# A change to a kernel

A Trainium2 kernel in Tile. Each change is traced through the code before it is run; then its result is given, and at the end why.

## The inputs

From the reference program:

~~~python
D_MODEL = 2048
BATCH = 1
SEQ = 256
DEPTH = 2
N_MIXERS = 2
N_LAYERS_A = (DEPTH + N_MIXERS - 1) // N_MIXERS
N_LAYERS_B = DEPTH // N_MIXERS
CHUNK = 64
EPS = 1e-6
A_HEADS = 8
A_DV = D_MODEL // A_HEADS
A_DK = A_DV // 2
A_QK = A_HEADS * A_DK
A_V = A_HEADS * A_DV
A_IN = 2 * A_QK + 2 * A_V + 4 * A_HEADS
B_EXPAND = 128
B_HEADS = D_MODEL // B_EXPAND
B_DK = B_EXPAND
B_DV = D_MODEL // B_HEADS
B_F = B_HEADS * B_DK
B_V = B_HEADS * B_DV
B_IN = 3 * B_F + 2 * B_V
D_FF = 5504
CONV_W = 3
kernel_name = "hybrid_mlstm_hgrn2_convglu_encoder"
_drawn_inputs = setup_inputs
def setup_inputs(seed: int = 0) -> dict:
    key = jax.random.key(seed)
    ks = jax.random.split(key, 20)
    f32 = jnp.float32
    nrm = lambda k, shape, scale: jax.random.normal(k, shape, f32) * scale
    i_bias = -3.0 + 0.1 * jax.random.normal(ks[0], (N_LAYERS_A, 2, A_HEADS), f32)
    f_bias = jnp.linspace(3.0, 6.0, A_HEADS, dtype=f32) + 0.1 * jax.random.normal(ks[1], (N_LAYERS_A, 2, A_HEADS), f32)
    b_gate = jnp.stack([i_bias[:, 0], f_bias[:, 0], i_bias[:, 1], f_bias[:, 1]], axis=1).reshape(N_LAYERS_A, 4 * A_HEADS)
    return {
        "x": jax.random.normal(ks[2], (BATCH, SEQ, D_MODEL), f32),
        "norm_mix_g": 1.0 + nrm(ks[3], (DEPTH, D_MODEL), 0.02),
        "norm_ffn_g": 1.0 + nrm(ks[4], (DEPTH, D_MODEL), 0.02),
        "mlstm_w_in": nrm(ks[5], (N_LAYERS_A, D_MODEL, A_IN), D_MODEL ** -0.5),
        "mlstm_b_gate": b_gate,
        "mlstm_head_g": 1.0 + nrm(ks[6], (N_LAYERS_A, A_V), 0.02),
        "mlstm_w_out": nrm(ks[7], (N_LAYERS_A, A_V, D_MODEL), A_V ** -0.5),
        "hgrn_w_in": nrm(ks[8], (N_LAYERS_B, D_MODEL, B_IN), D_MODEL ** -0.5),
        "hgrn_lb": nrm(ks[9], (DEPTH, B_F), 0.5),
        "hgrn_head_g": 1.0 + nrm(ks[10], (N_LAYERS_B, B_V), 0.02),
        "hgrn_w_out": nrm(ks[11], (N_LAYERS_B, B_V, D_MODEL), B_V ** -0.5),
        "ffn_w_up": nrm(ks[12], (DEPTH, D_MODEL, 2 * D_FF), D_MODEL ** -0.5),
        "ffn_conv_w": nrm(ks[13], (DEPTH, CONV_W, D_FF), CONV_W ** -0.5),
        "ffn_conv_b": nrm(ks[14], (DEPTH, D_FF), 0.02),
        "ffn_w_down": nrm(ks[15], (DEPTH, D_FF, D_MODEL), D_FF ** -0.5),
        "final_g": 1.0 + nrm(ks[16], (D_MODEL,), 0.02),
    }
def setup_inputs(seed=0):
    import zlib
    import numpy as np
    out = dict(_drawn_inputs(seed))
    spreads = {}
    factors = {'mlstm_head_g': 3.77,
     'hgrn_head_g': 21.318,
     'ffn_conv_b': 3.556,
     'final_g': 8.444,
     'norm_ffn_g': 3.522}
    for name, (base, spread) in spreads.items():
        noise = np.random.default_rng([zlib.crc32(name.encode()), seed]).standard_normal(out[name].shape)
        drawn = base * np.exp(spread * noise) if base else spread * noise
        out[name] = __import__('jax').numpy.asarray(drawn.astype(out[name].dtype))
    for name, factor in factors.items():
        out[name] = (out[name] * factor).astype(out[name].dtype)
    return out
~~~

## The kernel

This version passes the check below. Parts that the changes do not touch are left out, as marked.

~~~python
from contextlib import ExitStack
import numpy as np
import concourse.bass as bass
import concourse.tile as tile
from concourse import mybir
F32 = mybir.dt.float32
F32R = mybir.dt.float32r
I32 = mybir.dt.int32
AF = mybir.ActivationFunctionType
ALU = mybir.AluOpType
PSUM = bass.MemoryType.PSUM
P = 128
T = 256
D = 2048
KT = D // P
FT = 5504 // P
FA = 22
FB = FT - FA
AH = 8
BH = 16
EPS = 1e-6
QSCALE = 128 ** -0.5
BIG = 1.0e4
NEG = -3.0e38
_COLS = [
# ... lines 26 to 32 left out
NPP = _n
STEP = 1.9
SPREAD = 2.4
LOOK = 3
RAW = 3
WB = 4
MORE = 2
MIX = 5
LEAD = 48
TEMP = 3
GATES = 4 * AH
SEVEN = ((1, 2, 3, 4, 5, 6, 7, 8, 9), (1, 2, 3, 4, 5, 6, 7, 8)), ((1, 2, 3, 4, 5, 6, 7, 8, 9), (1, 2, 3, 4, 5, 6, 7, 8))
FLY = (2,), (5,), (2,), (5,)
FIRST = 6
SPLIT = (0, 2, 5), (0, 2, 5)
END = 3
SCRATCH = 4096
SEVEN_MIX = (2, 4, 6)
QUAD = 32
TMS = (0, 4, 8, 11, 15, 18, 21)
LEVELS = (1, 2, 4, 8, 16, 32, 64)
FINE = 5
C_ID, C_MF, C_MB, C_SUM, C_LV = 0, 128, 384, 640, 768
MASKS = C_LV - C_MF
NCST = C_LV + FINE * QUAD
def trunk_kernel(ctx, tc, xT, x_d, fg_d, pp_d, cst_d, w_gate, w_first, w_aq, w_ak, w_av, w_ao, w_aout, w_ao2,
# ... lines 59 to 61 left out
    keep = ctx.enter_context(tc.tile_pool(name="keep", bufs=1))
    wpool = ctx.enter_context(tc.tile_pool(name="wpool", bufs=1))
    ev = ctx.enter_context(tc.tile_pool(name="ev", bufs=1))
    psm = ctx.enter_context(tc.tile_pool(name="psm", bufs=4, space=PSUM))
    psa = ctx.enter_context(tc.tile_pool(name="psa", bufs=4, space=PSUM))
    pp = keep.tile([P, NPP], F32, name="pp")
    ident = keep.tile([P, P + 32], F32, name="ident")[:, 0:P]
    ones = keep.tile([P, T], F32, name="ones")
    pad = keep.tile([P, 8], F32, name="pad")
    hmx = keep.tile([P, 2], F32, name="mhalf")
    hm = keep.tile([P, 2, D], F32, name="hm")
    def col(name, i):
        o = OFF[name] + i
        return pp[:, o:o + 1]
    def aux(name):
        return psa.tile([P, 512], F32, tag="aux", name=name)
    class Side:
        def __init__(self):
            self.now, self.jobs = 0.0, []
        def push(self, gen):
            self.jobs.append([gen, self.now])
        def step(self, job):
            try:
                job[1] = self.now + (next(job[0]) or STEP)
            except StopIteration:
                self.jobs.remove(job)
        def tick(self, dt):
            self.now += dt
            for job in list(self.jobs):
                if job[1] <= self.now:
                    self.step(job)
        def until(self, ready):
            while not ready():
                assert self.jobs
                for job in list(self.jobs):
                    self.step(job)
        def drain(self):
            self.until(lambda: not self.jobs)
    side, held = Side(), []
    class Chunk:
        def __init__(self, kind, src, nk, x, done, before=None, last=False, swap=(), first=False, paced=False, fixed=False):
            self.last, self.swap, self.first, self.paced, self.fixed = last, swap, first, paced, fixed
            self.kind, self.src, self.nk, self.x, self.done, self.before = kind, src, nk, x, done, before
            self.width = {"fm": 256, "tm": 512, "st": 512}[kind]
    pin = tc.keep_in_program_order
    turns = dict(w=0, t=0)
    def load_raw(src, b0, b1, start=nc.sync.dma_start):
        raw = wpool.tile([P, 2048], F32, tag="raw", bufs=RAW, name="raw")
        start(raw[:, :b1 - b0], src[:, b0:b1])
        return raw
    def split_weights(chunks):
        def parts(r, m, pin=lambda ins: ins, more=None):
            where, bufs = wpool, WB
            if more is not None:
                turns["w"] += 1
                if turns["w"] % 3 == 0:
                    where, bufs = more, MORE
            wh, wl = (where.tile([P, 1024], F32R, tag=n, bufs=bufs, name=n) for n in ("wh", "wl"))
            pin(act.copy(wh[:, :m], r))
            pin(dve.tensor_tensor(wl[:, :m], r, wh[:, :m].bitcast(F32), ALU.subtract))
            return wh, wl
        first, loaded = chunks[0], []
        raws = first.load(loaded, chunks[1])
        for k in range(KT):
            for i in range(k, k + 2 if k else 1) if k % 2 == 0 else ():
                first.x(i, pin)
            wh, wl = parts(raws[k], 512, pin)
            if k == 1:
                first.x(1, pin)
            yield wh, wl, 1
        for ch in chunks[1:]:
# ... lines 133 to 136 left out
            for b0 in range(0, total, 2048):
                b1 = min(total, b0 + 2048)
                raw = loaded.pop(0) if loaded else load_raw(ch.src, b0, b1, late if ch.paced else nc.sync.dma_start)
                for c0 in range(0, b1 - b0, 1024):
                    m = min(1024, b1 - b0 - c0)
                    at = b0 + c0 if ch is chunks[1] else total
                    if at == 0:
                        first.gate()
                    if at < LOOK * 1024:
                        wh, wl = parts(raw[:, c0:c0 + m], m, pin)
                    elif ch is chunks[2] and b0 == c0 == 0:
                        wh, wl = parts(raw[:, c0:c0 + m], m, first.behind_v)
                    else:
# ... lines 150 to 153 left out
    def temporary(pool_, name):
        ff = pool_.name == "ff"
        return pool_.tile([P, 1536], F32, tag="avc" if ff else name, bufs=TEMP if ff else 2, name=name)
    def split_squares(ch, parts):
        units, raws, kept = (ch.nk + 1) // 2, {}, {}
        side.until(lambda: all(ch.waits))
        def raw(u):
            if u not in raws and u < units:
                n = 1536 if u in ch.stored else min(2048, 1024 * ch.nk - 2048 * u)
                raws[u] = load_raw(ch.src, 2048 * u, 2048 * u + n)
                if u in ch.stored:
                    kept[u] = temporary(ch.pool, "T")
                    nc.sync.dma_start(kept[u], ch.stored[u][:, 0:1536])
                    nc.sync.dma_start(raws[u][:, 1536:2048], ch.stored[u][:, 1536:2048])
            return raws.get(u)
        def combine(u):
            r, T = raw(u), temporary(ch.pool, "T")
            B11, B22, B21, B12 = (r[:, j * 512:(j + 1) * 512] for j in range(4))
            T2, T3, T4 = (T[:, j * 512:(j + 1) * 512] for j in range(3))
            for x, y, out in ((B12, B22, T3), (B12, B11, B12), (B22, B12, T2), (B21, T2, T4)):
                dve.tensor_tensor(out, x, y, ALU.subtract)
            kept[u] = T
        for u in range(units):
            r = raw(u)
            yield *parts(r[:, 0:1024], 1024, more=ch.pool), 1
            if u + 1 in ch.seven and u + 1 not in ch.stored:
                combine(u + 1)
            if u in ch.seven:
                yield *parts(kept[u][:, 0:1024], 1024, more=ch.pool), 1
            if 2 * u + 1 < ch.nk:
                yield *parts(r[:, 1024:2048], 1024, more=ch.pool), 1
            if u in ch.seven:
                yield *parts(kept[u][:, 1024:1536], 512, more=ch.pool), 1
    def banks():
        return [psm.tile([P, 512], F32, tag="mm", name="mm") for _ in range(2)]
    def squares_by_seven(ch, fetch, ready):
        P1, P6, P7, P5 = psm_ = banks() + banks()
        C11, C12, C21, C22 = psa_ = [aux("pc") for _ in range(4)]
        begun = set()
        held.append(ch)
        def product(ps, x, w, stop, pin=lambda ins: ins, bank=None):
            (xh, xl), (wh, wl) = x, w
            bank = bank or id(ps)
            for i, (a, b) in enumerate(((xh, wh), (xh, wl), (xl, wh))):
                pin(pe.matmul(ps, a, b, start=bank not in begun, stop=stop and i == 2))
                begun.add(bank)
        def half(x, t):
            return x[:, t * P:(t + 1) * P], x[:, T + t * P:T + (t + 1) * P]
        def block(p, i):
            return tuple(w[:, i * 512:(i + 1) * 512] for w in p)
        def ending(u0):
            while len(ready) < ch.nk - 2 * u0:
                fetch()
            for t in range(2):
                c, todo, left = (C11, C12, C21, C22)[2 * t:2 * t + 2], [], iter(ready)
                for k in range(2 * u0, ch.nk, 2):
                    p, x0 = next(left)[:2], half(ch.x(k), t)
                    todo += [(0, x0, block(p, 0))]
                    if k + 1 == ch.nk:
                        todo += [(1, x0, block(p, 1))]
                        break
                    q, x1 = next(left)[:2], half(ch.x(k + 1), t)
                    todo += [(1, x1, block(p, 1)), (0, x1, block(q, 0)), (1, x0, block(q, 1))]
                if t:
                    todo.sort(key=lambda o: o[0])
                end = [max(i for i, o in enumerate(todo) if o[0] == j) for j in range(2)]
                tail = [o for o in todo if o[0]] if t else []
                for i, (j, x, w) in enumerate(todo[:len(todo) - len(tail)]):
                    product(c[j], x, w, i == end[j], pin)
                if t:
                    rest, n = psm.tile([P, 512], F32, tag="mm", name="rest"), len(tail) - 1
                    for i, (_, x, w) in enumerate(tail):
                        product(c[1][:, 0:256], x, [v[:, 0:256] for v in w], i == n, pin, id(c[1]))
                    for i, (_, x, w) in enumerate(tail):
                        product(rest[:, 0:256], x, [v[:, 256:512] for v in w], i == n, pin, id(rest))
                    c = (*c, rest)
                ch.half(c, t)
        units, last = (ch.nk + 1) // 2, max(ch.seven)
        for u in range(units):
            if ch.last and u == units - END:
                ending(u)
                held.pop()
                return
# ... lines 237 to 239 left out
            if 2 * u + 1 == ch.nk:
                x = ch.x(2 * u)
                for ps, t, w in ((C11, 0, 0), (C12, 0, 1), (C21, 1, 0), (C22, 1, 1)):
                    product(ps, half(x, t), block(p[:2], w), True)
                side.tick(2.7)
                break
            x0, x1 = ch.x(2 * u), ch.x(2 * u + 1)
            A11, A21, A12, A22 = half(x0, 0), half(x0, 1), half(x1, 0), half(x1, 1)
            def products(*them):
                for ps, x, w in them:
                    product(ps, x, w, u == last and ps in psm_)
                    side.tick(0.65)
            def piece():
                fetch()
                q = ready.pop(0)[:2]
                return block(q, 0), block(q, 1)
            B11, B22 = block(p[:2], 0), block(p[:2], 1)
            if u in ch.seven:
                S1, S3, S2, S4 = ch.sums(u)
                products((P1, A11, B11), (C12, S4, B22))
# ... lines 260 to 280 left out
        def fetch():
            p = next(pieces, None)
            if p is not None:
                ready.append(p)
        for _ in range(LOOK):
            fetch()
        for ch in chunks:
# ... lines 288 to 328 left out
    def split(dst, src, gcol, pin=lambda ins: ins):
        pin(act.activation(dst[:, 0:T], src, AF.Copy, scale=gcol))
        pin(dve.scalar_tensor_tensor(dst[:, T:2 * T], src, gcol, dst[:, 0:T].bitcast(F32), ALU.mult, ALU.subtract))
    def fm_sum(mp, ps, dst):
        b = mp.tile([P, T], F32, tag="b", bufs=3, name="b")
        act.copy(b, ps[:, T:2 * T])
        dve.tensor_tensor(dst, ps[:, 0:T], b, ALU.add)
    def fm_scaled(mp, ps, R, dst, scale=None):
        fm_sum(mp, ps, dst)
        if scale is None:
            dve.tensor_tensor(dst, dst, R, ALU.mult)
        else:
            dve.scalar_tensor_tensor(dst, dst, scale, R, ALU.mult, ALU.mult)
    def late(dst, src):
        tc.keep_in_program_order(nc.sync.dma_start(dst, src))
    class Norm:
        def __init__(self, gname, goff):
            self.g, self.o = gname, goff
            self.xs, self.rc_, self.R_ = [None] * KT, None, None
        def take(self, k, src, g=None, *pin):
            self.xs[k] = keep.tile([P, 2 * T], F32R, tag=f"xt{k}", name=f"xt{k}")
            split(self.xs[k], src, col(self.g, self.o + k) if g is None else g, *pin)
        def squares(self, c, pin=lambda ins: ins):
            if c == 0:
                self.ss = ev.tile([P, 2, 4], F32, tag="ss8", bufs=2, name="ss8")
            cs = slice(512 * c, 512 * c + 512)
            for t in range(2):
                square(hm[:, t, cs], self.ss[:, t, c:c + 1], pin)
        def total(self, pin=lambda ins: ins):
            ss = self.ss
            pin(dve.tensor_tensor(ss[:, :, 0:2], ss[:, :, 0:2], ss[:, :, 2:4], ALU.add))
            pin(dve.tensor_tensor(ss[:, :, 0:1], ss[:, :, 0:1], ss[:, :, 1:2], ALU.add))
        def add(self, c):
            self.squares(c)
            side.push(self.turn(c))
        def turn(self, c):
# ... lines 365 to 367 left out
            for k0 in (4 * c, 4 * c + 2):
                pz = psm.tile([P, 512], F32, tag="mm", name="pz") if held else aux("pz")
# ... lines 370 to 380 left out
        def finish(self):
            sums = [self.ss[:, t, 0:1] for t in range(2)]
            rc = ev.tile([P, 2], F32, tag="rc", bufs=2, name="rc")
            for t in range(2):
                dve.tensor_scalar(rc[:, t:t + 1], sums[t], 1.0 / D, EPS, ALU.mult, ALU.add)
            pool.tensor_tensor(rc, rc, hmx, ALU.pow)
            self.rc_ = rc
        def spread(self):
            dg = ev.tile([P, T], F32, tag="dg", bufs=1, name="dg")
            for t in range(2):
                dve.tensor_scalar(dg[:, t * P:(t + 1) * P], ident, self.rc_[:, t:t + 1], None, ALU.mult)
            pr = aux("pr")
            for t in range(2):
                pe.matmul(pr[:, t * P:(t + 1) * P], ones[:, 0:P], dg[:, t * P:(t + 1) * P], start=True, stop=True)
            self.R_ = ev.tile([P, T], F32, tag="R", bufs=2, name="R")
            act.copy(self.R_, pr[:, 0:T])
        @property
        def R(self):
            side.until(lambda: self.R_ is not None)
            return self.R_
        @property
        def rc(self):
            side.until(lambda: self.rc_ is not None)
            return self.rc_
        def x(self, k):
            side.until(lambda: self.xs[k] is not None)
            return self.xs[k]
    class FinalNorm:
        def begin(self, mp):
            small = mp.tile([P, 64], F32, name="fss")
            self.ss = small[:, 0:8].rearrange("p (a b) -> p a b", a=2)
            self.rc = small[:, 8:10]
        def load(self):
            self.g = [keep.tile([P, 512], F32, tag=f"xt{c}", name=f"fg{c}") for c in range(4)]
            for c in range(4):
                pool.dma_start(self.g[c], fg_d[:, c * 512:(c + 1) * 512].broadcast_to([P, 512]))
        def add(self, c):
            cs = slice(512 * c, 512 * c + 512)
            for t in range(2):
                square(hm[:, t, cs], self.ss[:, t, c:c + 1])
            side.push(self.scale(c))
        def scale(self, c):
            cs = slice(512 * c, 512 * c + 512)
            yield 3.0
            for t in range(2):
                dve.tensor_tensor(hm[:, t, cs], hm[:, t, cs], self.g[c], ALU.mult)
                yield 2.0
            if c == 1:
                ss = self.ss
                dve.tensor_tensor(ss[:, :, 0:1], ss[:, :, 0:1], ss[:, :, 1:2], ALU.add)
                dve.tensor_scalar(self.rc, ss[:, :, 0], 1.0 / D, EPS, ALU.mult, ALU.add)
        def half(self, ps, t):
            side.drain()
            ss, rc = self.ss[:, t], self.rc[:, t:t + 1]
            dve.tensor_tensor(hm[:, t, 1024:1536], hm[:, t, 1024:1536], ps[0], ALU.add)
            square(hm[:, t, 1024:1536], ss[:, 2:3])
            dve.tensor_scalar(rc, ss[:, 2:3], 1.0 / D, rc, ALU.mult, ALU.add)
            last = keep.tile([P, 512], F32, tag=f"xt{4 + t}", name="fl")
            h = hm[:, t, 1536:2048]
            dve.tensor_tensor(h, h, ps[1], ALU.add)
            m = 256 if t else 512
            dve.scalar_tensor_tensor(last[:, 0:m], h[:, 0:m], 1.0 / D, h[:, 0:m], ALU.mult, ALU.mult, accum_out=ss[:, 3:4])
            dve.tensor_tensor(rc, rc, ss[:, 3:4], ALU.add)
            if t:
                h = h[:, m:512]
                dve.tensor_tensor(h, h, ps[2][:, 0:m], ALU.add)
                dve.scalar_tensor_tensor(last[:, m:512], h, 1.0 / D, h, ALU.mult, ALU.mult, accum_out=ss[:, 2:3])
                dve.tensor_tensor(rc, rc, ss[:, 2:3], ALU.add)
            pool.tensor_tensor(rc, rc, hmx[:, 0:1], ALU.pow)
            pieces = (0, 512), (1024, 1536), (512, 1024), (1536, 2048)
            if t:
                pieces = (0, 256), (1536, 1792), (256, 512), (1792, 2048), (512, 1024), (1024, 1536)
            for a, b in pieces:
                h = hm[:, t, a:b]
                if b <= 1024:
                    act.activation(h, h, AF.Copy, scale=rc)
                else:
                    dve.scalar_tensor_tensor(h, h, rc, self.g[a // 512][:, a % 512:a % 512 + b - a], ALU.mult, ALU.mult)
                (nc.scalar if a == 512 else nc.sync).dma_start(out[t, :, a:b], h)
    def square(src, total, pin=lambda ins: ins):
        jk = ev.tile([P, 512], F32, tag="jk", bufs=1, name="jk")
        pin(act.activation(jk, src, AF.Square, accum_out=total))
    def head_scale(ss, width):
        rs = ev.tile([P, 2], F32, tag="rs", bufs=6, name="rs")
        dve.tensor_scalar(rs, ss, 1.0 / width, EPS, ALU.mult, ALU.add)
        pool.tensor_tensor(rs, rs, hmx, ALU.pow)
        return rs
    def project(wsrc, nk, x, norm):
        def done(c):
            def f_(ps):
                for t in range(2):
                    h = hm[:, t, 512 * c:512 * c + 512]
                    dve.tensor_tensor(h, h, ps[t], ALU.add)
                if norm is not None:
                    norm.add(c)
            return f_
        return [Chunk("tm", wsrc(c), nk, x, done(c)) for c in range(4)]
    def slot(j, name, more=None):
        where = keep if j < KT else more
        return where.tile([P, 2 * T], F32R, tag=f"yt{j}", name=f"{name}{j}")
    def token_sums(mp, i, a, b, S, last=None, to=None):
        m = 384 if last else 512
        if to is None:
            sx = mp.tile([P, 2 * m], F32R, tag=f"sx{i}", name="sx")
            to = sx[:, 0:m], sx[:, m:2 * m]
        hi, lo = to
        for i, (x, y, op) in enumerate(((a[:, P:T], b[:, P:T], ALU.add), (a[:, P:T], a[:, 0:P], ALU.subtract),
                                        (S[:, 0:P], a[:, 0:P], ALU.subtract), (b[:, 0:P], S[:, 2 * P:3 * P], ALU.subtract))):
            dve.tensor_tensor(S[:, i * P:(i + 1) * P], x, y, op)
        act.copy(hi, S[:, 0:m])
        dve.tensor_tensor(lo, S[:, 0:m], hi.bitcast(F32), ALU.subtract)
        if last:
            act.copy(last[0], S[:, m:512])
            dve.tensor_tensor(last[1], S[:, m:512], last[0].bitcast(F32), ALU.subtract)
        return [(hi[:, i * P:(i + 1) * P], lo[:, i * P:(i + 1) * P]) for i in range(m // P)] + ([last] if last else [])
    def pair(src, nk, c0, x, sums, norm, seven):
        def part(t, c):
            o = 512 * (c0 + c)
            return hm[:, t, o:o + 512]
        def mid(ps):
            P1, P6, P7, P5 = ps
            u = ev.tile([P, 512], F32, tag="jk", bufs=1, name="u")
            act.copy(u, P1)
            dve.tensor_tensor(part(0, 0), part(0, 0), P1, ALU.add)
            dve.tensor_tensor(u, u, P6, ALU.add)
            dve.tensor_tensor(part(0, 1), part(0, 1), P5, ALU.add)
            dve.tensor_tensor(part(0, 1), part(0, 1), u, ALU.add)
            dve.tensor_tensor(part(1, 1), part(1, 1), P5, ALU.add)
            dve.tensor_tensor(u, u, P7, ALU.add)
            pool.tensor_tensor(part(1, 0), part(1, 0), u, ALU.add)
            pool.tensor_tensor(part(1, 1), part(1, 1), u, ALU.add)
        def done(ps):
            for c in range(2):
                for t in range(2):
                    h = part(t, c)
                    dve.tensor_tensor(h, h, ps[2 * t + c], ALU.add)
                if norm is not None and c == 0:
                    norm.add(c0)
            if norm is not None:
                side.push(second())
        def second():
            yield 3.0
            norm.add(c0 + 1)
        ch = Chunk("st", src, nk, x, done)
        ch.mid, ch.seven, ch.sums = mid, seven, sums
        ch.stored, ch.waits, ch.pool, ch.ends, ch.rest = {}, (), None, False, False
# ... lines 527 to 529 left out
        def load(i):
            if i < len(todo):
                r = tiles(i)
                for j in range(2):
                    start(r[j], todo[i][0][:, j * 1024:(j + 1) * 1024])
                loaded.append(r)
# ... lines 536 to 552 left out
    def prepare_early(mp, layer, first, period):
        todo, finished = early[layer]
        side.push(prepare(lambda i: [mp.tile([P, 1024], F32, tag=f"p{j}", name="praw") for j in range(2)],
                          todo, first, period, finished, late, False))
    def store(ch, src, u, todo):
        ch.stored[u] = tscr[turns["t"]]
        turns["t"] += 1
        todo.append((src[:, 2048 * u:2048 * (u + 1)], ch.stored[u]))
    def mixed(w, w2, x, norm, close, layer=None):
        c0, _, _, c3 = project(lambda c: w[c // 3], KT, x, norm)
        op, SX, first = ExitStack(), {}, c0.done
        def sums(u):
            side.until(lambda: u in SX)
            return SX[u]
        two = pair(w2, KT, 1, x, sums, norm, SEVEN_MIX)
        if layer is not None:
            for u in SEVEN_MIX:
                store(two, w2, u, early[layer][0])
            two.waits = [early[layer][1]]
        def token():
            for i, u in enumerate(SEVEN_MIX):
                f = temporary(two.pool, "f")
                for j in range(2):
                    y = x(2 * u + j).bitcast(F32)
                    dve.tensor_tensor(f[:, j * T:(j + 1) * T], y[:, 0:T], y[:, T:2 * T], ALU.add)
                SX[u] = token_sums(two.pool, i, f[:, 0:T], f[:, T:2 * T], f[:, 2 * T:4 * T])
                yield 5.0
        def done(ps):
            side.drain()
            close()
            two.pool = op.enter_context(tc.tile_pool(name="op", bufs=1))
            two.pool.tile([P, LEAD], F32, name="lead")
            first(ps)
            side.push(token())
        c0.done, c3.before = done, op.close
        return [c0, two, c3]
    def mlstm(norm, nxt):
        YT = [None] * KT
        H = 64
        stack, startup = ExitStack(), ExitStack()
        masks = stack.enter_context(tc.tile_pool(name="mk", bufs=1)).tile([P, MASKS], F32, name="masks")
        MF, MB, SUM = (masks[:, o - C_MF:o - C_MF + n] for o, n in ((C_MF, 256), (C_MB, 256), (C_SUM, 128)))
        sp = startup.enter_context(tc.tile_pool(name="sp", bufs=1))
        gx = sp.tile([P, KT + KT * T], F32, name="gx")
        wg = sp.tile([P, KT * GATES], F32, name="wg")
        gw = wg.rearrange("p (k c) -> p k c", k=KT)
        hx = gx[:, KT:].rearrange("p (k t) -> p k t", k=KT)
        box = {}
        def load(loaded, follower):
            raws = [keep.tile([P, 512], F32, tag=f"yt{k}", name=f"raw{k}") for k in range(KT)]
            def w(k):
                pin(nc.sync.dma_start(raws[k], w_first[:, k * 512:(k + 1) * 512]))
            def x(q, a, b):
                q.dma_start(gx[:, a:b], xT[:, a:b])
            x(nc.scalar, 0, KT + T)
            x(nc.scalar, KT + T, KT + 2 * T)
            w(0)
            w(1)
            for k in range(2, KT, 2):
                pin(nc.sync.dma_start(gx[:, KT + k * T:KT + (k + 2) * T], xT[:, KT + k * T:KT + (k + 2) * T]))
                w(k)
                w(k + 1)
            late(wg, w_gate)
            for b in (0, 2048):
                r = wpool.tile([P, 2048], F32, tag="raw", bufs=RAW, name="raw")
                loaded.append(r)
                for c in (0, 1024):
                    late(r[:, c:c + 1024], follower.src[:, b + c:b + c + 1024])
            for c in range(2):
                for t in range(2):
                    late(hm[:, t, c * 1024:(c + 1) * 1024], x_d[t, :, c * 1024:(c + 1) * 1024])
            late(ident, cst_d[:, C_ID:C_ID + P])
            late(masks, cst_d[:, C_MF:C_LV])
            late(pp, pp_d)
            return raws
        def first_x(k, pin=None):
            if pin is not None:
                norm.take(k, hx[:, k], gx[:, k:k + 1], pin)
            return norm.xs[k]
        def begin():
            c = stack.enter_context(tc.tile_pool(name="cols", bufs=1))
            box["cc"] = c.tile([P, 2, H], F32, name="cc")
            box["emn"] = c.tile([P, 2, H], F32, name="emn")
            mp = box["mp"] = stack.enter_context(tc.tile_pool(name="ml", bufs=1))
            box["V"] = [mp.tile([P, 2, 2, 258], F32R, name=name) for name in ("Vh", "Vl")]
            for i, v in enumerate(box["V"]):
                for t in range(2):
                    pool.tensor_copy(v[:, t, :, 256:258], pad[:, 4 * i:4 * i + 4].rearrange("p (a b) -> p a b", a=2))
        def gates(gs):
            with tc.tile_pool(name="gt", bufs=1) as gp:
                R = norm.R
                gz = gp.tile([P, T], F32, name="gz")
# ... lines 645 to 648 left out
                xf = gp.tile([H, T], F32, tag="xf", name="xf")
                e = gp.tile([H, T], F32, name="e")
                u = gp.tile([H, T], F32, tag="u", name="u")
                l = gp.tile([H, T], F32, tag="l", name="l")
                lf = gp.tile([H, T], F32, name="lf")
# ... lines 654 to 663 left out
                B = gp.tile([H, T], F32, tag="l", name="B")
# ... lines 665 to 671 left out
                C = gp.tile([H, T + 2], F32, name="C")
                M = gp.tile([H, T + 2], F32, tag="u", name="M")
                m = gp.tile([H, T], F32, tag="xf", name="m")
# ... lines 675 to 681 left out
                def turn():
                    pt = aux("pt")
                    for t in range(2):
                        pe.transpose(pt[:, t * H:(t + 1) * H], C[:, 1 + t * P:1 + (t + 1) * P], ident[0:H, 0:H])
                        pe.transpose(pt[:, P + t * H:P + (t + 1) * H], m[:, t * P:(t + 1) * P], ident[0:H, 0:H])
                    act.copy(box["cc"], pt[:, 0:P].rearrange("p (a b) -> p a b", a=2))
                    act.activation(box["emn"], pt[:, P:2 * P].rearrange("p (a b) -> p a b", a=2), AF.Exp, scale=-1.0)
# ... lines 689 to 695 left out
        def two_parts(ps, name, scale=None):
            z = box["mp"].tile([P, T], F32, tag="qk", bufs=2, name="qk")
            zs = box["mp"].tile([P, 2 * T], F32R, tag=name, bufs=2, name=name)
            fm_scaled(box["mp"], ps, norm.R, z, scale)
            act.copy(zs[:, 0:T], z)
            dve.tensor_tensor(zs[:, T:2 * T], z, zs[:, 0:T].bitcast(F32), ALU.subtract)
            return zs
        def weights(hd):
            mp, cc = box["mp"], box["cc"]
            Mb = mp.tile([P, 2, T], F32, tag="Mb", bufs=2, name="Mb")
            for dr in range(2):
                r = dr * 32 + hd
                pool.dma_start(Mb[:, dr], mscr[r:r + 1].broadcast_to([P, T]))
            W = mp.tile([P, 768], F32, tag="W", bufs=2, name="W")
            for lo, hi, s, dr, t0, mk in segs:
                cs = cc[:, s, dr * 32 + hd:dr * 32 + hd + 1]
                dve.scalar_tensor_tensor(W[:, lo:hi], Mb[:, dr, t0:t0 + hi - lo], cs, mk, ALU.subtract, ALU.max)
            act.activation(W, W, AF.Exp, scale=-1.0)
            return W
        def head(st, j):
# ... lines 716 to 718 left out
            S = aux("S")
# ... lines 720 to 724 left out
            Wh = mp.tile([P, 768], F32R, tag="Wh", bufs=2, name="Wh")
            Wl = mp.tile([P, 768], F32R, tag="Wl", bufs=2, name="Wl")
# ... lines 727 to 729 left out
            y = mp.tile([P, 2, T], F32, tag="y", bufs=2, name="y")
            for t, dr, terms in ((0, 0, ((0, 0),)), (0, 1, ((384, 0), (512, 1))),
# ... lines 732 to 736 left out
                rd = mp.tile([P, 1], F32, tag="rd", bufs=4, name="rd")
# ... lines 738 to 745 left out
            ss = mp.tile([P, 2], F32, tag="ss", bufs=2, name="ss")
            for t in range(2):
                jk = ev.tile([P, 512], F32, tag="jk", bufs=1, name="jk")
# ... lines 749 to 768 left out
        chunks = []
        for pr in range(AH // 2):
            st = dict(pr=pr, y=[None, None], W=[None, None])
            def done_v(ps, pin=lambda ins: ins, st=st):
                Vh, Vl = box["V"]
                for t in range(2):
                    v, sc = ps[t].rearrange("p (a b) -> p a b", a=2), norm.rc[:, t:t + 1]
                    pin(act.activation(Vh[:, t, :, 0:256], v, AF.Copy, scale=sc))
                    pin(dve.scalar_tensor_tensor(Vl[:, t, :, 0:256], v, sc, Vh[:, t, :, 0:256].bitcast(F32),
                                                 ALU.mult, ALU.subtract))
                st["V"] = (Vh, Vl)
            def done_q(ps, st=st):
                st["q"] = [two_parts(ps[j], "q", QSCALE) for j in range(2)]
                for j in range(2):
                    st["W"][j] = weights(2 * st["pr"] + j)
            def done_k(ps, st=st):
                st["k"] = [two_parts(ps[j], "k") for j in range(2)]
                for j in range(2):
                    side.push(head(st, j))
            def done_o(ps, st=st):
                sg = box["mp"].tile([P, 2, 512], F32, tag="sg", bufs=1, name="sg")
                for t in range(2):
                    act.activation(sg[:, t], ps[t], AF.Sigmoid, scale=norm.rc[:, t:t + 1])
                st["sg"] = sg
                side.push(finish(st))
            def gate():
                pin(dve.tensor_tensor(gw, gw, gx[:, 0:KT].unsqueeze(2).broadcast_to([P, KT, GATES]), ALU.mult))
            def sums():
                for c in range(4):
                    norm.squares(c, pin)
                norm.total(pin)
            def done_first(ps, done_v=done_v):
# ... lines 801 to 804 left out
                gs = ev.tile([P, T], F32, tag="gs", name="gs")
# ... lines 806 to 813 left out
            def note(ins):
                last[ins.ins.engine] = ins.ins.name
                return pin(ins)
            def behind_v(ins):
                tc.add_manual_dep(ins.ins, last[ins.ins.engine],
                                  mybir.DependencyInfo(mybir.DependencyClass.NoSync, mybir.DependencyReason.DATA),
                                  reason="order")
                return ins
            def start(gs):
                yield 6.0
                norm.spread()
                yield 1.0
                gates(gs)
# ... lines 827 to 834 left out
        def yx(k):
            side.until(lambda: YT[k] is not None)
            return YT[k]
        return chunks + mixed(w_aout, w_ao2, yx, nxt, stack.close)
    def hgrn(norm, nxt):
        YT = [None] * KT
        stack = ExitStack()
        box = {}
        def begin():
            mp = box["mp"] = stack.enter_context(tc.tile_pool(name="hg", bufs=1))
            box["lv"] = mp.tile([P, 2 * P], F32, name="lv")
# ... lines 846 to 848 left out
            lb = box["lb"] = mp.tile([P, KT], F32, name="lb")
            oml = box["oml"] = mp.tile([P, KT], F32, name="oml")
            t0 = mp.tile([P, 2, KT], F32, name="t0")
            t1 = mp.tile([P, KT], F32, name="t1")
# ... lines 853 to 864 left out
        def blocks(z, h):
            return bass.AP(z.tensor, z.offset, [list(z.ap[0]), [640, 2], [2 * h, T // (2 * h)], [T + h, 2], [1, h]])
        def gview(g, n, h):
            return bass.AP(g.tensor, g.offset + 1, [list(g.ap[0]), [n, 2], [2, n // 2], [n - 1, 2], [0, h]])
        def take(hd, what, ps):
            mp = box["mp"]
            st = heads[hd]
            if what == 0:
                st["q"] = mp.tile([P, T], F32, tag="q", bufs=2, name="q")
                fm_scaled(mp, ps, norm.R, st["q"], box["oml"][:, hd:hd + 1])
                st["QK"] = mp.tile([P, 1280], F32, tag="QK", bufs=2, name="QK")
                st["G"] = mp.tile([P, 768], F32, tag="G0", bufs=2, name="G")
# ... lines 877 to 879 left out
            KZ, QZ, G = st["QK"][:, 0:512], st["QK"][:, 640:1152], st["G"]
            z = mp.tile([P, T], F32, tag="z", bufs=2, name="z")
# ... lines 882 to 890 left out
            else:
                st["ks"] = mp.tile([P, T], F32, tag="ks", bufs=2, name="ks")
                pool.tensor_tensor(st["ks"], KZ[:, 0:T], KZ[:, T:2 * T], ALU.add)
                side.push(head(hd))
        def head(hd):
# ... lines 896 to 899 left out
            QK = st["QK"]
            KZ, QZ = QK[:, 0:640], QK[:, 640:1280]
            q, ks, G = st["q"], st["ks"], st["G"]
            AT = mp.tile([P, 4, P], F32, tag="AT", bufs=2, name="AT")
            AD = mp.tile([P, 2, QUAD], F32, tag="AD", bufs=2, name="AD")
            def gather(h):
                i = box["turn"] % (4 + MIX)
                box["turn"] += 1
                if i < 4:
                    m = keep.tile([P, 2, T], F32, tag=f"yt{KT - 4 + i}", name=f"kq{i}")
                else:
                    m = mp.tile([P, 2, T], F32, tag="kq", bufs=MIX, name="kq")
                act.copy(m, blocks(QK, h))
                return m[:, 0], m[:, 1]
            def product(pd, k, q, n, at):
                for b in range(8):
                    o, c, t = b % 4 * QUAD, b // 4 * pd.shape[1] // 2, at(b)
                    c += t % P if pd.shape[1] == T else 0
                    pe.matmul(pd[o:o + QUAD, c:c + n], k[:, b * QUAD:(b + 1) * QUAD], q[:, t:t + n], start=True, stop=True)
            def both(ps):
                return ps.rearrange("p (a b) -> p a b", a=2)
# ... lines 921 to 925 left out
            for li, h in enumerate(LEVELS):
# ... lines 927 to 929 left out
                if h < 64:
                    ms.append(gather(2 * h))
                    n //= 2
                    G2 = mp.tile([P, 3 * n], F32, tag=f"G{h}", bufs=2, name="G2")
                    pool.tensor_tensor(G2, G[:, 0:6 * n:2], G[:, 1:6 * n:2], ALU.mult)
                    G = G2
# ... lines 936 to 960 left out
            y = mp.tile([P, T], F32, tag="y", bufs=4, name="y")
            ss = mp.tile([P, 2], F32, tag="ss", bufs=2, name="ss")
# ... lines 963 to 967 left out
            for t in range(2):
                jk = ev.tile([P, 512], F32, tag="jk", bufs=1, name="jk")
# ... lines 970 to 989 left out
        chunks, vs, gs, fs = [], [], [], []
        for qd in range(BH // 4):
            four = dict()
            def done_v(ps, four=four):
                four["V"] = box["mp"].tile([P, 2, 512], F32, tag="V", bufs=1, name="V")
                for t in range(2):
                    act.activation(four["V"][:, t], ps[t], AF.Copy, scale=norm.rc[:, t:t + 1])
            def done_g(ps, four=four, qd=qd):
                sg = four["sg"] = box["mp"].tile([P, 2, 512], F32, tag="sg", bufs=1, name="sg")
                for t in range(2):
                    act.activation(sg[:, t], ps[t], AF.Sigmoid, scale=norm.rc[:, t:t + 1])
                    dve.scalar_tensor_tensor(sg[:, t], ps[t], norm.rc[:, t:t + 1], sg[:, t], ALU.mult, ALU.mult)
                side.push(finish(qd, four))
            vs.append(Chunk("tm", w_bv[qd], KT, norm.x, done_v, begin if qd == 0 else None, paced=True))
            gs.append(Chunk("tm", w_bg[qd], KT, norm.x, done_g, paced=True))
            for i in range(6):
                def done_i(ps, i=i, qd=qd):
                    for f in range(2):
                        r = 2 * i + f
                        take(4 * qd + r // 3, r % 3, ps[f])
                n = 6 * qd + i
                fs.append(Chunk("fm", w_bq[n], KT, norm.x, done_i, swap=(2, 13) if n in TMS else (4, 15), paced=True))
            for j in range(4):
                heads[4 * qd + j]["qd"] = four
        for n, ch in enumerate(fs):
            if n in TMS:
                i = TMS.index(n)
                chunks.append((vs, gs)[i % 2][i // 2])
            chunks.append(ch)
        chunks.append(gs[3])
        def yx(k):
            side.until(lambda: YT[k] is not None)
            return YT[k]
        return chunks + mixed(w_bout, w_bo2, yx, nxt, stack.close, 1)
    def ffn(layer, norm, nxt):
        stack = ExitStack()
        ending = isinstance(nxt, FinalNorm)
        box = {}
        chunks, pairs, lists = [], [], []
        def begin():
            box["mp"] = stack.enter_context(tc.tile_pool(name="ff", bufs=1))
            box["mp"].tile([P, LEAD], F32, name="lead")
            for ch in pairs:
                ch.pool = box["mp"]
            if ending:
                nxt.begin(box["mp"])
        def done_up(f, i, GT, SX, seven):
            def go(ps):
# ... lines 1038 to 1044 left out
                dve.tensor_tensor(av, av, R.unsqueeze(1).broadcast_to([P, 2, T]), ALU.mult)
                cw = [col("conv_w", (layer * 3 + w) * FT + f) for w in range(3)]
                act.activation(c, a, AF.Identity, bias=col("conv_b", layer * FT + f), scale=cw[1])
                dve.scalar_tensor_tensor(c[:, 1:T], a[:, 0:T - 1], cw[0], c[:, 1:T], ALU.mult, ALU.add)
                dve.scalar_tensor_tensor(c[:, 0:T - 1], a[:, 1:T], cw[2], c[:, 0:T - 1], ALU.mult, ALU.add)
# ... lines 1050 to 1053 left out
                dve.tensor_tensor(g[:, T:2 * T], c, g[:, 0:T].bitcast(F32), ALU.subtract)
                GT.append(g)
                if i % 2 and i // 2 in seven:
                    n = seven.index(i // 2)
                    z, to = (GT[i - 1][:, P:T], GT[i - 1][:, T + P:2 * T]), None
                    if ending and seven is SEVEN[1][1] and n + 1 == len(seven):
                        z, to = None, [mp.tile([P, 768], F32R, tag=f"sx{n + j}", name="sx")[:, 0:2 * T] for j in range(2)]
                    SX[i // 2] = token_sums(mp, n, box["c"], c, avc[:, 0:2 * T], z, to)
                box["c"] = c
            return go
        for part, (f0, nf) in enumerate(((0, FA), (FA, FB))):
            GT, SX, todo, finished = [], {}, [], []
            lists.append((todo, finished))
            def prep(todo=todo, finished=finished, nf=nf):
                if not pairs[0].pool:
                    begin()
                side.push(prepare(lambda i: [box["mp"].tile([P, 1024], F32, tag=("wh", "wl")[i % 2], bufs=MORE, name="praw")
                                             for _ in range(2)],
                                  todo, 18.0, (nf * 10.4 - 26.0) / len(todo), finished, late, True))
            for i in range(nf):
                chunks.append(Chunk("fm", w_up[layer, f0 + i], KT, norm.x, done_up(f0 + i, i, GT, SX, SEVEN[layer][part]),
                                    prep if i == 0 else None,
                                    swap=(0, 2) if part and i == 0 else (3,) if f0 + i == 1 else (), paced=True,
                                    fixed=part + i > 0))
            def two(src, c0, norm, seven, fly, shares, GT=GT, SX=SX, nf=nf):
                ch = pair(src, nf, c0, lambda k: GT[k], lambda u: SX[u], norm, seven)
                ch.waits, left = [], [u for u in seven if u not in fly]
                for n, (todo, finished) in zip(shares, [early[layer]] + lists):
                    for u in left[:n]:
                        store(ch, src, u, todo)
                    if n:
                        ch.waits.append(finished)
                    left = left[n:]
                assert not left
                pairs.append(ch)
                return ch
            w0, w1 = w_d0[layer][:, f0 * 1024:(f0 + nf) * 1024], w_d3[layer] if part else w_d1[layer]
            seven, fly = SEVEN[layer][part], FLY[2 * layer + part]
            n = len(seven) - len(fly)
            chunks.append(two(w0, 0, nxt if part else None, seven, fly, (0, 0, n) if part else (FIRST, n - FIRST)))
            if part and ending:
                seven, fly = seven[:-1], ()
            chunks.append(two(w1, 2, nxt if part and not ending else None, seven, fly, SPLIT[layer] if part else (0, n)))
            if part:
                chunks[-1].last = ending
                if ending:
                    chunks[-2].before, chunks[-1].half = nxt.load, nxt.half
                else:
                    chunks[-1].ends = True
# ... lines 1103 to 1113 left out
    chunks = mlstm(n0, n1)
# ... lines 1115 to 1118 left out
    def swap():
        close0()
        b()
# ... lines 1122 to 1127 left out
def _cols(w, width):
    K, N = w.shape
    v = w.reshape(K // P, P, N // width, width).transpose(2, 1, 0, 3)
    return np.ascontiguousarray(v).reshape(N // width, P, (K // P) * width)
def _pcol(v):
    return np.asarray(v).reshape(-1, P).T
# ... lines 1134 to 1146 left out
def layout(x, norm_mix_g, norm_ffn_g, mlstm_w_in, mlstm_b_gate, mlstm_head_g, mlstm_w_out, hgrn_w_in, hgrn_lb,
           hgrn_head_g, hgrn_w_out, ffn_w_up, ffn_conv_w, ffn_conv_b, ffn_w_down, final_g):
    A = np.asarray
# ... lines 1150 to 1154 left out
    def squares(v):
        m = len(v) // 2
        w = v[:2 * m].reshape(m, 2, P, 2, 512)
        w = np.stack([w[:, 0, :, 0], w[:, 1, :, 1], w[:, 1, :, 0], w[:, 0, :, 1]], axis=2)
        w = w.transpose(1, 0, 2, 3).reshape(P, m * 2048)
        return np.ascontiguousarray(np.concatenate([w, v[2 * m:].transpose(1, 0, 2, 3).reshape(P, -1)], axis=1))
    def outer(w):
        return np.ascontiguousarray(_cols(w, 512)[[0, 3]]), squares(w.reshape(KT, P, 4, 512)[:, :, 1:3])
# ... lines 1163 to 1170 left out
        xT=np.concatenate([_pcol(A(norm_mix_g)[0]), A(x)[0].T.reshape(KT, P, T).transpose(1, 0, 2).reshape(P, KT * T)], axis=1),
# ... lines 1172 to 1186 left out
def build(nc, ins, out_shape=(2, P, D), **kw):
    ap = {k: nc.dram_tensor("in_" + k, a.shape, mybir.dt.from_np(a.dtype), kind="ExternalInput").ap()
          for k, a in ins.items()}
    out = nc.dram_tensor("out", out_shape, F32, kind="ExternalOutput").ap()
    mscr = nc.dram_tensor("mscr", (64, T), F32, kind="Internal").ap()
    tscr = nc.dram_tensor("tscr", (len(SEVEN_MIX) + 2 * sum(len(s) for layer in SEVEN for s in layer), P, 2048), F32, kind="Internal").ap()
    with tile.TileContext(nc, schedule_with_timeline_sim=True) as tc:
        with ExitStack() as ctx:
            trunk_kernel(ctx, tc, ap["xT"], ap["x"], ap["fg"], ap["pp"], ap["cst"], ap["w_gate"], ap["w_first"],
                         ap["w_aq"], ap["w_ak"], ap["w_av"],
                         ap["w_ao"], ap["w_aout"], ap["w_ao2"], ap["w_bq"], ap["w_bv"], ap["w_bg"],
                         ap["w_bout"], ap["w_bo2"], ap["w_up"], ap["w_d0"], ap["w_d1"], ap["w_d3"], out, mscr, tscr, **kw)
def kernel(**inputs):
    import concourse.bacc as bacc
    from concourse.bass_utils import run_bass_kernel_spmd
    ins = layout(**inputs)
    nc = bacc.Bacc("TRN2", target_bir_lowering=False, num_devices=1, dynamic_dma_scratch_size=SCRATCH)
    build(nc, ins)
    r = run_bass_kernel_spmd(nc, [{"in_" + k: a for k, a in ins.items()}], core_ids=[0])
    got = r.results[0]["out"]
    return np.ascontiguousarray(got).reshape(1, T, D)
~~~

## The check

Each version is built for the chip and then run in the instruction-level simulator with its race detector on. The run must end, and the outputs must be finite and agree with the reference within bounds. A version can fail by a data race, a semaphore race, a deadlock, NaN or inf, wrong values, a read of memory that it has not written, or a refusal by the build. The simulator fills memory that was never written with NaN and refuses most reads of bytes that still belong to an earlier tile. Tile gives a tile its slot at its first write; tiles of one tag take their slots in the order in which the code first writes them, while other ready work may be reordered; a deadlock over slots is found when the kernel is built.

## Change 1, to the kernel above

~~~diff
--- before.py
+++ after.py
@@ -41,8 +41,8 @@
 LEAD = 48
 TEMP = 3
 GATES = 4 * AH
-SEVEN = ((1, 2, 3, 4, 5, 6, 7, 8, 9), (1, 2, 3, 4, 5, 6, 7, 8)), ((1, 2, 3, 4, 5, 6, 7, 8, 9), (1, 2, 3, 4, 5, 6, 7, 8))
-FLY = (2,), (5,), (2,), (5,)
+SEVEN = ((1, 2, 3, 4, 5, 6, 7, 8, 9), (1, 2, 3, 4, 5, 6, 7, 8)), ((1, 2, 3, 4, 5, 6, 7, 8, 9), (0, 1, 2, 3, 4, 5, 6, 7))
+FLY = (2,), (5,), (2,), (2,)
 FIRST = 6
 SPLIT = (0, 2, 5), (0, 2, 5)
 END = 3
@@ -123,7 +123,7 @@
         first, loaded = chunks[0], []
         raws = first.load(loaded, chunks[1])
         for k in range(KT):
-            for i in range(k, k + 2 if k else 1) if k % 2 == 0 else ():
+            for i in (k,) if k in (0, 2, 3) else (k, k + 1) if k % 2 == 0 else ():
                 first.x(i, pin)
             wh, wl = parts(raws[k], 512, pin)
             if k == 1:
@@ -220,14 +220,16 @@
                 tail = [o for o in todo if o[0]] if t else []
                 for i, (j, x, w) in enumerate(todo[:len(todo) - len(tail)]):
                     product(c[j], x, w, i == end[j], pin)
+                wide = 512
                 if t:
+                    wide = 512 if id(c[1]) in begun else 256
                     rest, n = psm.tile([P, 512], F32, tag="mm", name="rest"), len(tail) - 1
                     for i, (_, x, w) in enumerate(tail):
                         product(c[1][:, 0:256], x, [v[:, 0:256] for v in w], i == n, pin, id(c[1]))
                     for i, (_, x, w) in enumerate(tail):
                         product(rest[:, 0:256], x, [v[:, 256:512] for v in w], i == n, pin, id(rest))
                     c = (*c, rest)
-                ch.half(c, t)
+                ch.half(c, t, wide)
         units, last = (ch.nk + 1) // 2, max(ch.seven)
         for u in range(units):
             if ch.last and u == units - END:
@@ -429,7 +431,7 @@
                 ss = self.ss
                 dve.tensor_tensor(ss[:, :, 0:1], ss[:, :, 0:1], ss[:, :, 1:2], ALU.add)
                 dve.tensor_scalar(self.rc, ss[:, :, 0], 1.0 / D, EPS, ALU.mult, ALU.add)
-        def half(self, ps, t):
+        def half(self, ps, t, wide):
             side.drain()
             ss, rc = self.ss[:, t], self.rc[:, t:t + 1]
             dve.tensor_tensor(hm[:, t, 1024:1536], hm[:, t, 1024:1536], ps[0], ALU.add)
@@ -437,7 +439,7 @@
             dve.tensor_scalar(rc, ss[:, 2:3], 1.0 / D, rc, ALU.mult, ALU.add)
             last = keep.tile([P, 512], F32, tag=f"xt{4 + t}", name="fl")
             h = hm[:, t, 1536:2048]
-            dve.tensor_tensor(h, h, ps[1], ALU.add)
+            dve.tensor_tensor(h[:, 0:wide], h[:, 0:wide], ps[1][:, 0:wide], ALU.add)
             m = 256 if t else 512
             dve.scalar_tensor_tensor(last[:, 0:m], h[:, 0:m], 1.0 / D, h[:, 0:m], ALU.mult, ALU.mult, accum_out=ss[:, 3:4])
             dve.tensor_tensor(rc, rc, ss[:, 3:4], ALU.add)
@@ -608,10 +610,10 @@
             x(nc.scalar, KT + T, KT + 2 * T)
             w(0)
             w(1)
-            for k in range(2, KT, 2):
-                pin(nc.sync.dma_start(gx[:, KT + k * T:KT + (k + 2) * T], xT[:, KT + k * T:KT + (k + 2) * T]))
-                w(k)
-                w(k + 1)
+            for k, n in [(2, 1), (3, 1)] + [(k, 2) for k in range(4, KT, 2)]:
+                pin(nc.sync.dma_start(gx[:, KT + k * T:KT + (k + n) * T], xT[:, KT + k * T:KT + (k + n) * T]))
+                for j in range(n):
+                    w(k + j)
             late(wg, w_gate)
             for b in (0, 2048):
                 r = wpool.tile([P, 2048], F32, tag="raw", bufs=RAW, name="raw")
@@ -1054,10 +1056,11 @@
                 dve.tensor_tensor(g[:, T:2 * T], c, g[:, 0:T].bitcast(F32), ALU.subtract)
                 GT.append(g)
                 if i % 2 and i // 2 in seven:
-                    n = seven.index(i // 2)
+                    n = seven.index(i // 2) - (seven[0] == 0)
                     z, to = (GT[i - 1][:, P:T], GT[i - 1][:, T + P:2 * T]), None
-                    if ending and seven is SEVEN[1][1] and n + 1 == len(seven):
-                        z, to = None, [mp.tile([P, 768], F32R, tag=f"sx{n + j}", name="sx")[:, 0:2 * T] for j in range(2)]
+                    if n < 0:
+                        z, to = None, [mp.tile([P, 768], F32R, tag=f"sx{len(seven) - 1 + j}", name="sx")[:, 0:2 * T]
+                                       for j in range(2)]
                     SX[i // 2] = token_sums(mp, n, box["c"], c, avc[:, 0:2 * T], z, to)
                 box["c"] = c
             return go
@@ -1089,11 +1092,10 @@
                 return ch
             w0, w1 = w_d0[layer][:, f0 * 1024:(f0 + nf) * 1024], w_d3[layer] if part else w_d1[layer]
             seven, fly = SEVEN[layer][part], FLY[2 * layer + part]
-            n = len(seven) - len(fly)
-            chunks.append(two(w0, 0, nxt if part else None, seven, fly, (0, 0, n) if part else (FIRST, n - FIRST)))
-            if part and ending:
-                seven, fly = seven[:-1], ()
-            chunks.append(two(w1, 2, nxt if part and not ending else None, seven, fly, SPLIT[layer] if part else (0, n)))
+            each = [u for u in seven if u], seven
+            n = len(each[0]) - len(fly)
+            chunks.append(two(w0, 0, nxt if part else None, each[0], fly, (0, 0, n) if part else (FIRST, n - FIRST)))
+            chunks.append(two(w1, 2, nxt if part and not ending else None, each[1], fly, SPLIT[layer] if part else (0, n)))
             if part:
                 chunks[-1].last = ending
                 if ending:
~~~

### Trace

1. The diff in order.
- Constants: `SEVEN[1][1]` becomes units 0..7 and `FLY[3]` becomes `(2,)`.
- `split_weights`: x parts 2 and 3 are taken singly.
- `ending`: a new `wide` is passed to `ch.half`, touching PSUM tile C22.
- `FinalNorm.half`: the add from `ps[1]` is cut to `wide` columns.
- mlstm `load`: the `gx` DMA for k=2,3 is split in two.
- `done_up`: index `n` shifts by one when `seven[0] == 0`, and unit 0 takes tags sx7 and sx8.
- `ffn`: `each` gives w0 the units without 0 and w1 all of them; `seven[:-1], ()` goes.

2. Startup loop. `(k,) if k in (0, 2, 3) else (k, k + 1) if k % 2 == 0 else ()` gives k=0:(0), k=1:(), then the kept `if k == 1: first.x(1, pin)`, k=2:(2), k=3:(3), k=4:(4,5), up to k=14:(14,15). All 16 are taken once. Is part 3 now too late for a matmul? It is written before `yield wh, wl, 1` of piece 3, and part 1 is already taken no earlier than its own piece. The consumer lines in `stream` are left out, but a consumer that takes piece k before using x(k) is served.

3. DMA pieces. The list is (2,1),(3,1),(4,2),...,(14,2). For k=2 the slice is `gx[:, KT+2T:KT+3T]`, for k=3 `KT+3T:KT+4T`, for k=14 `KT+14T:KT+16T`, the end of the tile. `w(k + j)` runs for 2, 3, 4..15. Every byte is loaded once, and Tile makes `take` wait for the DMA that wrote its slice.

4. Bookkeeping of stored units. Layer 1 part 1: `each[0]` = 1..7, fly (2,), so n=6, shares (0,0,6), and left = [1,3,4,5,6,7] is exhausted. For w1, left = [0,1,3,4,5,6,7], SPLIT (0,2,5) takes 0,1 in `lists[0]` and five in `lists[1]`; the assert holds. Other parts: part 0 has n=8, shares (6,2) and (0,8); layer 0 part 1 has n=7, with (0,0,7) and (0,2,5). Every `assert not left` holds. `tscr` has 3 + 2·34 = 71 rows, more than the units stored, since each pair leaves one on the fly.

5. Does unit 0 of w1 get its `kept[0]`? `combine` is only called for `u + 1`, so unit 0 is never combined there. But 0 is in `ch.stored`, and `raw(0)` sets `kept[u] = temporary(...)` and loads columns 0:1536 from `tscr`, with the altered B12 into `raws[u][:, 1536:2048]`. `side.until(lambda: all(ch.waits))` runs first, so the store has been traced. Unit 2 on the fly is combined during u=1. Closed by the share of two in `lists[0]`.

6. Token sums. At i=1, `n = 0 - 1 = -1`, so `to` is two [P,512] slices of sx7 and sx8, and m=512. `S` is `avc[:, 0:512]`, which fits four 128-column blocks; `box["c"]` was set at i=0. Units 1..7 get n=0..6, tags sx0..sx6, so nothing collides. Part 0 of this pool has nine units and made sx7 and sx8 with 2·384 = 768 columns, the same shape. Their old readers are part 0's pairs, listed in `chunks` before the part 1 ups, so a wait for release points backwards.

7. Is A21 of unit 0 needed unaltered? w0 still runs unit 0 plainly and reads `half(x0, 1)`. With `z = None` and `to` given, all four sums go to the new tiles and `GT[0]` is not overwritten. Units 1..7 overwrite A21 in `GT[i - 1]`, and both pairs take all of those by seven products. Unit 8 is now plain in both and gets no sums; `i // 2 in seven` is false, so its A21 survives.

8. Unit 0 as the first seven-product unit of w1. nk=21, so units=11 and `ending(8)` follows u=7; last is 7. Lines 260-280 are left out, but `mid` forms part (1,1) wholly from P1, P6, P7 and P5, which indicates that C22 gets no product in a seven-unit. With units 0..7 all so, C22 would reach `ending` unwritten. Does something then read unwritten PSUM?

9. In `ending`, t=1: `wide = 512 if id(c[1]) in begun else 256` runs before the tail. The tail writes `c[1][:, 0:256]` with bank `id(c[1])`; the first matmul has start=True if the bank is not begun, then accumulates. Columns 256:512 of the tail go to `rest`, whose own id likewise starts. If C22 was untouched, `wide` is 256 and `half` adds only `ps[1][:, 0:256]`; if touched, it is 512. Then `h[:, 256:512]` gets `ps[2][:, 0:256]`. For t=0, wide stays 512 and C12 is also written by the plain products with full width. Either hidden case is covered.

10. Does the late first write of C22 upset the aux tag? psa has 4 banks; C11, C12 and C21 take three. `turn` uses psm while `held`, and `FinalNorm.scale` takes no PSUM, so a fourth bank stays for C22. `rest` needs an mm bank after `mid` has read P1..P5, as before. P1..P5 are now first written at unit 0, once w0's `mid` has released its mm banks; that `mid` is at w0's unit 7, well earlier.

11. Piece slots. The phase of `turns["w"] % 3` shifts. `ending` holds five pieces at once (two for each of units 8 and 9, one for 10). Any five consecutive pieces put one or two in the ff pool and three or four in wpool; the limits are 2 and 4. Unit 0 holds pieces like any other seven-unit. The raw and avc rings keep their counts.

12. `half` arguments: the only class with `half` is FinalNorm, called with three arguments now. Operands are fp32 PSUM and SBUF on VectorE, with one PSUM tensor each, which the Trainium skill's PSUM page permits. `max(ch.seven)` and membership work for a list.

13. No fault is found. The riskiest new access is the read of C22 when no unit before `ending` has written it; `wide`, taken before the tail, closes it, and the storing of unit 0 closes the missing `combine(0)`. What remains is the left-out body of `squares_by_seven`, `stream` and `prepare`. The forecast is a pass.

Verdict before the run: it passes the check (chance of passing: 87 in 100).

### Result

The version passed the check. It also gave the right result on a Trainium2 chip.

## Why change 1 passed

A near version read memory that it had not written, or went out of bounds:

~~~text
RuntimeError: Attempt to read data for psum tensor pc_23503 (id: 500) accessed memory that's potentially conflicting with
  - pc_23063 (line 77, 
~~~

From that version to this one:

~~~diff
--- before.py
+++ after.py
@@ -221,5 +221,7 @@
                 for i, (j, x, w) in enumerate(todo[:len(todo) - len(tail)]):
                     product(c[j], x, w, i == end[j], pin)
+                wide = 512
                 if t:
+                    wide = 512 if id(c[1]) in begun else 256
                     rest, n = psm.tile([P, 512], F32, tag="mm", name="rest"), len(tail) - 1
                     for i, (_, x, w) in enumerate(tail):
@@ -228,5 +230,5 @@
                         product(rest[:, 0:256], x, [v[:, 256:512] for v in w], i == n, pin, id(rest))
                     c = (*c, rest)
-                ch.half(c, t)
+                ch.half(c, t, wide)
         units, last = (ch.nk + 1) // 2, max(ch.seven)
         for u in range(units):
@@ -430,5 +432,5 @@
                 dve.tensor_tensor(ss[:, :, 0:1], ss[:, :, 0:1], ss[:, :, 1:2], ALU.add)
                 dve.tensor_scalar(self.rc, ss[:, :, 0], 1.0 / D, EPS, ALU.mult, ALU.add)
-        def half(self, ps, t):
+        def half(self, ps, t, wide):
             side.drain()
             ss, rc = self.ss[:, t], self.rc[:, t:t + 1]
@@ -438,5 +440,5 @@
             last = keep.tile([P, 512], F32, tag=f"xt{4 + t}", name="fl")
             h = hm[:, t, 1536:2048]
-            dve.tensor_tensor(h, h, ps[1], ALU.add)
+            dve.tensor_tensor(h[:, 0:wide], h[:, 0:wide], ps[1][:, 0:wide], ALU.add)
             m = 256 if t else 512
             dve.scalar_tensor_tensor(last[:, 0:m], h[:, 0:m], 1.0 / D, h[:, 0:m], ALU.mult, ALU.mult, accum_out=ss[:, 3:4])
~~~

The easiest place to break is C22, the last of the four `aux("pc")` tiles, in the ending pair. `SEVEN[1][1]` is now units 0 to 7, so every unit before `ending` runs by seven products. The printed `mid` forms `part(1, 1)` from P1, P5, P6 and P7, and nothing printed puts a seven-unit product into C22. Before the change, unit 0 ran plainly and could start that bank.

In `ending` at t=1 the tail writes only `c[1][:, 0:256]`; columns 256 to 511 go to `rest`. The line `wide = 512 if id(c[1]) in begun else 256` is taken before the tail, and `half` adds `ps[1][:, 0:wide]`. `rest` then supplies the other 256 columns.

The near version differs only there: `dve.tensor_tensor(h, h, ps[1], ALU.add)` read all 512. Its message says a read of `pc_23503` touched memory potentially conflicting with `pc_23063`. The pair is thus two `pc` tiles; likely they are this C22 and the earlier pair's tile in that bank. The rule, from the check's description and the message, is that bytes a tile never wrote still belong to the earlier tile and most reads of them are refused.

The trace in hindsight. The forecast was right. Steps 8 and 9 decided it: they asked whether C22 reaches `ending` unwritten and found the `wide` line that limits the read. The near version's message settles the hidden half, that C22 was not wholly written before the tail.

Step 4 has one false clause: 71 rows exceed the stored units "since each pair leaves one on the fly". The `mixed` pair with a layer stores all three, and `w0` of layer 1 part 1 also omits unit 0. Stores are 3 + 59 = 62; the 9 spare rows are eight fly units plus that one. The conclusion stands.

Steps 2 and 8 leaned on left-out lines of `stream` and `squares_by_seven`; the pass settles the doubts about these and `prepare`.

To carry over. When a change makes every earlier unit skip an accumulator, check whether a later partial-width write becomes that PSUM tile's first one, and whether each reader is cut to the columns written.
